# A change to a kernel

A Trainium2 kernel in raw Bass. Each change is traced through the code before it is run; then its result is given, and at the end why.

## The inputs

From the reference program:

~~~python
D_MODEL = 1024
BATCH = 1
SEQ = 512
DEPTH = 1
D_MIX = D_MODEL
D_ATTN = D_MIX // 2
D_SSM = D_MIX - D_ATTN
ATTN_HEADS = 4
ATTN_QK_DIM = D_ATTN // (2 * ATTN_HEADS)
ATTN_V_DIM = D_ATTN // ATTN_HEADS
SSM_GROUP_WIDTH = 16
SSM_GROUPS = D_SSM // SSM_GROUP_WIDTH
SSM_STATE = 64
D_IN_PROJ = 3 * D_ATTN + D_SSM
N_EXPERTS = 32
TOP_K = 4
D_FF = D_MODEL
SWIGLU_LIMIT = 7.0
SWIGLU_ALPHA = 1.702
Q_BLOCK = 128
MOE_BLOCK = 128
RMS_EPS = 1e-6
DT_MIN = 1e-3
DT_MAX = 1e-1
MASK_VALUE = -1e30
D_RNN = 1024
RNN_BLOCKS = 8
RNN_BLOCK_W = D_RNN // RNN_BLOCKS
CONV_W = 4
LRU_C = 8.0
N_HEADS = 8
HEAD_DIM = 128
D_ATTN_2 = N_HEADS * HEAD_DIM
ROT_DIM = HEAD_DIM // 4
ROPE_THETA = 500000.0
DILATED_GROUPS = ((128, 1), (512, 4), (2048, 16))
NEG_INF = -1e30
IN_WIDTHS = (D_RNN, D_RNN, D_ATTN_2, D_ATTN_2, D_ATTN_2, D_ATTN_2, D_MODEL, D_MODEL)
D_IN = sum(IN_WIDTHS)
IN_SPLITS = [int(s) for s in np.cumsum(IN_WIDTHS)[:-1]]
NORM_EPS = 1e-6
_drawn_inputs = setup_inputs
def setup_inputs(seed=0):
    out = dict(first_inputs(seed))
    for name, value in second_inputs(seed + 1).items():
        if name != "x":
            out[name + "_2"] = value
    return out
def setup_inputs(seed=0):
    import zlib
    import numpy as np
    out = dict(_drawn_inputs(seed))
    spreads = {}
    factors = {'b_ada': 2.93,
     'norm1_g': 8.0,
     'lq1': 8.0,
     'lk1': 4.714,
     'lq2': 3.467,
     'lk2': 8.0,
     'subln_g': 7.765,
     'ssm_a_re': 64.0,
     'ssm_a_im': 43.776,
     'ssm_log_dt': 47.08,
     'ssm_b_re': 50.584,
     'ssm_b_im': 58.512,
     'ssm_c_re': 58.192,
     'ssm_c_im': 50.472,
     'b_glu': 8.0,
     'norm2_g': 4.314,
     'b_router': 4.579,
     'b1': 8.0,
     'b2': 8.0,
     'final_g': 5.856,
     'g_norm_2': 8.0,
     'b_mod_2': 6.179,
     'b_gate_2': 46.379,
     'conv_b_2': 8.0,
     'b_a_2': 64.0,
     'b_x_2': 64.0,
     'g_final_2': 8.04}
    for name, (base, spread) in spreads.items():
        noise = np.random.default_rng([zlib.crc32(name.encode()), seed]).standard_normal(out[name].shape)
        drawn = base * np.exp(spread * noise) if base else spread * noise
        out[name] = jnp.asarray(drawn.astype(out[name].dtype))
    for name, factor in factors.items():
        out[name] = (out[name] * factor).astype(out[name].dtype)
    return out
~~~

## The kernel

This version passes the check below. Parts that the changes do not touch are left out, as marked.

~~~python
from contextlib import ExitStack
import numpy as np
import concourse.bass as bass
import concourse.mybir as mybir
from concourse.alu_op_type import AluOpType as ALU
F32 = mybir.dt.float32
I32 = mybir.dt.int32
U32 = mybir.dt.uint32
ACT = mybir.ActivationFunctionType
AX_X = mybir.AxisListType.X
P = 128
S = 512
# ... lines 13 to 23 left out
ROWS_TO = 4
FIXED = 2
# ... lines 26 to 30 left out
PASSES = [(w, at, min(4, GROUPS_OF[w] - 4 * at)) for w in PLACES for at in range(-(-GROUPS_OF[w] // 4))]
# ... lines 32 to 62 left out
HEADS2 = 8
# ... lines 64 to 67 left out
MERGE_PAIRS = [(kind, j) for j in range(KT // 2) for kind in ("g_r", "g_a", "o_r", "o_a")] + [("o", j) for j in range(KT // 2)]
# ... lines 69 to 71 left out
COLS = {}
# ... lines 73 to 78 left out
CONSTS = {}
# ... lines 80 to 85 left out
def program(nc, io):
    with ExitStack() as ctx:
        pe, act, dve, pool, sp = nc.tensor, nc.scalar, nc.vector, nc.gpsimd, nc.sync
        sems, counts = {}, {}
        def sem(name):
            if name not in sems:
                sems[name] = ctx.enter_context(nc.semaphore(name.replace(" ", "_")))
            return sems[name]
# ... lines 94 to 101 left out
        ring = sb("ring", [P, 12, KT, P])
# ... lines 103 to 123 left out
        def col(name, k=0, n=1):
            at = COLS[name][0]
            return cols[:, at + k:at + k + n]
        def const(name, rows=P):
            at, width = CONSTS[name]
            return consts[0:rows, at:at + width]
        identity, ones, causal, dilated = (const(n) for n in ("identity", "ones", "causal", "dilated"))
        used = {"n": 0}
        def cell(n):
            used["n"] += n
            assert used["n"] <= 304
            return small[:, used["n"] - n:used["n"]]
# ... lines 136 to 138 left out
        mod_rows = [ring[:, 11, 4 * n:4 * n + 4, :].rearrange("p k n -> p (k n)") for n in range(2)]
        c_rows = [ring[:, 10 + n, :, :].rearrange("p k n -> p (k n)") for n in range(2)]
# ... lines 141 to 155 left out
        a_re, rho, theta, turn, cos_t, sin_t = (cell(16) for _ in range(6))
        w_re, w_im, w_neg = cell(16), cell(16), cell(16)
        biggest, sums = cell(8), cell(8)
# ... lines 159 to 173 left out
        p_t = ring[:, 8:10, :, :].rearrange("p a k n -> p (a k n)").rearrange("p (k s) -> p k s", k=TT)
        MAP_AT = [[(1, 384), (2, 0), (1, 0), (0, 0)], [(4, 384), (2, 256), (4, 0), (3, 0)]]
        PIECES = [(0, 1), (1, 0), (0, 0), (1, 2), (0, 2), (1, 3), (0, 3), (1, 1)]
        router = c_raw[:, :, :, :].rearrange("p a b c -> p (a b c)").rearrange("p (k n) -> p k n", k=KT)
        slot = [arena[:, 2048 * n:2048 * n + 2048] for n in (0, 1, 2, 3)]
        slot += [ring[:, 4 + 2 * n:6 + 2 * n, :, :].rearrange("p a k n -> p (a k n)") for n in range(4)]
        slot += [arena[:, 2048 * n:2048 * n + 2048] for n in (6, 7, 4, 5, 8, 9, 10, 11)]
        head = ring[:, 0:4, :, :].rearrange("p a k n -> p (a k n)")
# ... lines 182 to 216 left out
        def route(name, rows=P):
            at, width = ROUTE[name]
            return route_sb[0:rows, at:at + width]
# ... lines 220 to 237 left out
        v_sb = arena[:, 0:4096].rearrange("p (h t n) -> p h t n", h=HEADS2, t=TT)
# ... lines 239 to 242 left out
        PAIR_AT, PAIR_LOADED = (5, 7, 0), (16 * 2 * (9 - ROWS_TO), 16 * 2 * (9 - ROWS_TO), 16 * (6 + HEADS2))
        sums_of = [ring[:, 2:5, :, :].rearrange("p a k n -> p (a k n)")[:, 1536 * n:1536 * n + 1536].rearrange("p (a k n) -> p a k n", a=3, k=4) for n in range(2)]
        def four_sums(parts):
            return [part.rearrange("p (k s) -> p k s", k=4) for part in parts]
        h_sums = four_sums([ring[:, n, :, :].rearrange("p k n -> p (k n)") for n in (9, 10, 11)] + [flat[:, 3584:4608]])
# ... lines 248 to 271 left out
        def sync_engine():
            def mod_slabs(g, half):
                return io["mod_slabs"][g * 8 + 4 * half:g * 8 + 4 * half + 4].rearrange("a p (k n) -> p a k n", k=KT)
            def load_mod_half(g, half):
                sp.wait_ge(sem("mod halves used"), MOD_HALVES.index((0, 0)) + 1 if (g, half) == (2, 0) else 2 * g + half)
                sp.dma_start(ring[:, 4:8, :, :], mod_slabs(g, half)).then_inc(sem("slot 4 loaded"), 16)
            def load_slab_of(n):
                if n >= 4:
                    sp.wait_ge(sem("proj slabs used"), n - 3)
                sp.dma_start(ring[:, n % 4, :, :], io["proj_slabs"][n].rearrange("p (k n) -> p k n", k=KT)).then_inc(sem(f"slot {n % 4} loaded"), 16)
# ... lines 282 to 284 left out
            for half in range(2):
                sp.dma_start(ring[:, 4 + 4 * half:8 + 4 * half, :, :], mod_slabs(0, half)).then_inc(sem(f"slot {4 + 4 * half} loaded"), 16)
                sp.dma_start(early[half], mod_slabs(1, half)).then_inc(sem(f"early slabs {half} loaded"), 16)
# ... lines 288 to 298 left out
            def clear_blocks(first, past):
                sp.dma_start(y_rows[PLACE_ROWS + first * ROWS:PLACE_ROWS + past * ROWS, :].rearrange("(b c) d -> c b d", c=ROWS),
                             zeros.unsqueeze(1).to_broadcast([P, past - first, D])).then_inc(sem("y cleared"), 16)
            for n, at in zip(range(8, 11), ((2, 1), (3, 0), (3, 1))):
                load_slab_of(n)
                load_mod_half(*at)
            def load_dots(*numbers):
                for n in numbers:
                    if n < 4:
                        sp.wait_ge(sem("mod halves used"), len(MOD_HALVES))
                    else:
                        sp.wait_ge(sem("dots"), n - 3)
                    sp.dma_start(ring[:, 4 + n % 4, :, :], io["dot_slabs"][n].rearrange("p (k n) -> p k n", k=KT)).then_inc(sem(f"slot {4 + n % 4} loaded"), 16)
# ... lines 312 to 323 left out
            def load_chunk(n, s, e, c):
                sp.dma_start(slot[s], io["w"][e, c]).then_inc(sem(f"weights {s} loaded"), 16)
# ... lines 326 to 354 left out
            sp.wait_ge(sem("proj slabs used"), 24)
# ... lines 356 to 359 left out
            for n in range(SLOTS, len(LOADS)):
# ... lines 361 to 367 left out
                sp.wait_ge(sem("chunks used"), free)
                sp.dma_start(slot[s], source).then_inc(sem(f"weights {s} loaded"), 16)
            sp.wait_ge(sem("chunks used"), STEP[(NP - 1, 7)])
            def load_v(half):
                sp.dma_start(ring[:, 4 + 4 * half:8 + 4 * half, :, :], io["v_slabs"][4 * half:4 * half + 4].rearrange("a p (k n) -> p a k n", k=KT)
                             ).then_inc(sem(f"slot {4 + 4 * half} loaded"), 16)
            load_v(0)
            n_over = sp.value_load(plan_i[0:1, EXPERTS:EXPERTS + 1], min_val=0, max_val=MAXO)
            with sp.Fori(0, TURNS) as turn_at:
                with sp.If(turn_at * TURN < n_over):
                    with sp.Fori(0, TURN) as block:
# ... lines 379 to 382 left out
                        for c in range(CHUNKS):
                            sp.wait_ge(sem("chunks used"), i * CHUNKS + (NP * CHUNKS))
                            sp.sem_inc(sem("held"), 1)
                            sp.dma_start(slot[OVER[c]], io["w"][bass.ds(expert, 1), c].rearrange("e p n -> (e p) n")).then_inc(sem(f"weights {OVER[c]} loaded"), 16)
            sp.wait_ge(sem("x_e kept"), n_over * KT + KT * NP)
            sp.sem_inc(sem("held"), 1)
            sp.wait_ge(sem("chunks used"), n_over * CHUNKS + NP * CHUNKS)
            sp.sem_inc(sem("held"), 1)
            sp.wait_ge(sem("first parts 3 gathered"), 16)
# ... lines 392 to 394 left out
            for s in range(4):
                if s == 3:
                    sp.wait_ge(sem("bias in banks"), len(SPREAD) + TT)
                sp.dma_start(ring[:, s, :, :], io["turn_slabs"][s].rearrange("p (k n) -> p k n", k=KT)).then_inc(sem(f"slot {s} loaded"), 16)
            def load_slab(kind, slot, at):
                sp.dma_start(ring[:, slot, :, :], io[f"{kind}_slabs"][at].rearrange("p (k n) -> p k n", k=KT)).then_inc(sem(f"slot {slot} loaded"), 16)
            sp.wait_ge(sem("v product"), 8)
            load_slab("turn", 4, 4)
            def load_pair(n):
                at = PAIR_AT[n % 3]
                sp.dma_start(ring[:, at:at + 2, :, :].rearrange("p a k n -> p (a k n)"), io["merge_pairs"][n]).then_inc(sem(f"slot {at} loaded"), 16)
# ... lines 406 to 412 left out
            for i in range(1, HEADS2):
                for s in range(5):
                    if s < 2:
                        swap_halves(i - 1, s)
                    sp.wait_ge(sem("turn slabs used"), 5 * (i - 1) + s + 1)
                    load_slab("turn", s, 5 * i + s)
            for s in range(2):
                swap_halves(HEADS2 - 1, s)
            sp.wait_ge(sem("turn slabs used"), 5 * (HEADS2 - 1) + 2)
            load_pair(2)
            for n in range(3, len(MERGE_PAIRS)):
                sp.wait_ge(sem("products"), 7 * (n - 3) + 7)
# ... lines 425 to 429 left out
        def tensor_engine():
# ... lines 431 to 438 left out
            def mod_row(g, half):
                condition = c_act[:, 0:8] if g < 6 else c_act[:, 8:16]
                if g == 0:
                    pe.wait_ge(sem(f"slot {4 + 4 * half} loaded"), 16)
                elif g == 1:
                    pe.wait_ge(sem(f"early slabs {half} loaded"), 16)
                else:
                    pe.wait_ge(sem("slot 4 loaded"), 16 * (2 * g + half - 2))
                bank = pair_bank(("row", g, half))
                weights = ring[:, 4 + 4 * half:8 + 4 * half, :, :] if g == 0 else early[half] if g == 1 else ring[:, 4:8, :, :]
# ... lines 449 to 451 left out
                mm.then_inc(sem("mod halves used"), 1)
            def mod_columns(g, halves=(0, 1)):
# ... lines 454 to 456 left out
                first, past = 4 * halves[0], 4 * halves[-1] + 4
                for n in range(first, past):
                    pe.matmul(bank[:, n:n + 1], row[n // 4][:, (n % 4) * P:(n % 4 + 1) * P], const("four"), start=(n == first), stop=False, skip_group_check=True)
                at = COLS["b_mod"][0] + 8 * g
                mm = pe.matmul(bank[:, first:past], identity, cols[:, at + first:at + past], start=False, stop=True, skip_group_check=True)
                mm.then_inc(sem("mod turned"), 2 if g > 1 else 1)
            def c_row(n):
                for half in range(2):
                    bank = pair_bank(("c", n, half))
                    for k in range(4):
                        at = 8 * n + 4 * half + k
                        mm = pe.matmul(bank[:, k * P:(k + 1) * P], c_act[:, at:at + 1].to_broadcast([P, P]), identity, start=True, stop=True, is_transpose=True, skip_group_check=True)
# ... lines 469 to 474 left out
            def slab_part(n, src, bank, ks):
                for k in ks:
# ... lines 477 to 480 left out
                    mm = pe.matmul(bank, ring[:, n % 4, k, :], src[:, k, :], start=(k == 0), stop=(k == KT - 1))
                return mm
            def slab_product(n, src, bank):
                pe.wait_ge(sem(f"slot {n % 4} loaded"), (n // 4 + 1) * 16)
                slab_part(n, src, bank, range(KT)).then_inc(sem("proj slabs used"), 1)
            def slab(n):
                slab_product(n, h_t, pair_bank(("slab", n)))
# ... lines 488 to 500 left out
            def u_half(s, half):
                if half == 0:
                    pe.wait_ge(sem(f"slot {s} loaded"), 16)
# ... lines 504 to 513 left out
            for s in range(4):
                u_half(s, 1).then_inc(sem("proj slabs used"), 1)
# ... lines 516 to 551 left out
            def scores_of(i):
                q_h, k_h = proj[:, 4 + i, :], proj[:, 8 + i, :]
                pe.wait_ge(sem("pair kept"), kept[("slab", 5 + 3 * i)])
# ... lines 555 to 560 left out
                for m, t in PIECES:
                    bank, at = MAP_AT[m][t]
# ... lines 563 to 565 left out
                    pe.matmul(psum[:, bank, at:at + P * (t + 1)], q_h[rows, t * P:(t + 1) * P], k_h[rows, 0:P * (t + 1)], start=True, stop=True, skip_group_check=True
                              ).then_inc(sem("score"), 1)
            def turn_v(i):
                vt_h = proj[:, 12 + i, :]
                pe.wait_ge(sem("pair kept"), kept[("slab", 6 + 3 * i)])
# ... lines 571 to 594 left out
            slab(4)
            mod_row(2, 0)
            chunk_sums(1)
            slab(5)
            mod_row(2, 1)
            chunk_sums(2)
            slab(6)
# ... lines 602 to 611 left out
            slab(7)
            scores_of(0)
            mod_row(3, 1)
            slab(8)
# ... lines 616 to 618 left out
            slab(9)
            s5_output(1)
            slab(10)
            c_row(1)
            s5_output(2)
            slab(11)
# ... lines 625 to 627 left out
            slab(12)
            turn_v(0)
            slab(13)
# ... lines 631 to 634 left out
            slab(14)
# ... lines 636 to 652 left out
            slab(15)
# ... lines 654 to 660 left out
            def mixed_without_last(n):
                pe.wait_ge(sem(f"slot {n % 4} loaded"), (n // 4 + 1) * 16)
# ... lines 663 to 677 left out
            def square_sum(k, first, last):
                for t in range(TT):
                    mm = pe.matmul(psum[:, 1, t:t + 1], h_t[:, k, t * P:(t + 1) * P], ones[:, 0:1], start=(first and t == 0), stop=last, skip_group_check=True)
                return mm
            for n in range(16, 24):
                if n >= 22:
                    pe.wait_ge(sem("x mixed"), n - 19)
                if n < 19:
                    slab_part(n, proj, psum[:, MIX_AT[n - 16], :], (KT - 1,)).then_inc(sem("proj slabs used"), 1)
# ... lines 687 to 748 left out
            def turn_x(tokens, src, at=0):
                rows = slice(TG * at, TG * at + tokens)
# ... lines 751 to 762 left out
            def up_chunk(groups, c, s):
                tokens = TG * groups
                for g in range(groups):
                    for j in range(4):
                        mm = pe.matmul(psum[32 * j:32 * j + 32, g, :], x_e[:, c * tokens + g * TG:c * tokens + g * TG + TG], slot[s][:, j * S:(j + 1) * S],
                                       start=False, stop=(c == 7), skip_group_check=True)
                mm.then_inc(sem("chunks used"), 1)
            def down_chunk(groups, c, s):
                for half in range(2):
                    for g in range(groups):
                        for j in range(4):
                            mm = pe.matmul(psum[32 * j:32 * j + 32, 6 + g // 2, (g % 2) * 256:(g % 2) * 256 + 256], h_e[:, g * 256 + half * P + 32 * c:g * 256 + half * P + 32 * c + 32],
                                           slot[s][:, half * D + j * 256:half * D + j * 256 + 256], start=(c == 0 and half == 0 and g % 2 == 0), stop=(c == 3 and half == 1), skip_group_check=True)
                mm.then_inc(sem("chunks used"), 1)
            def turn_h(groups):
                for g in range(groups):
                    for half in range(2):
                        at = (2 * g + half) % 4 * P
                        mm = pe.matmul(psum[:, 4 + g // 2, at:at + P], up_a[:, g * 256 + half * P:g * 256 + half * P + P], identity, start=True, stop=True, is_transpose=True, skip_group_check=True)
# ... lines 782 to 885 left out
            def v_rows(t, i):
                if t == 0:
                    pe.wait_ge(sem(f"slot {4 + 4 * i} loaded"), 32 if i else V_LOADED)
                else:
                    pe.wait_ge(sem("v rows kept"), 2 * t + i - 1)
                for k in range(KT):
                    pe.wait_ge(sem("h ready"), 8 + KT * t + k + 1)
                    mm = pe.matmul(psum[:, 4 + i, :], h_t[:, k, t * P:(t + 1) * P], ring[:, 4 * i + 4:4 * i + 8, k, :], start=(k == 0), stop=(k == KT - 1))
# ... lines 894 to 927 left out
            def turn_slab(i, s, bank):
                loaded = 16 * (7 + i) if s < 4 else V_LOADED + 16 * (1 + i)
                pe.wait_ge(sem(f"slot {s} loaded"), loaded)
                for k in range(KT):
                    mm = pe.matmul(psum[:, bank, :], ring[:, s, k, :], h_t[:, k, :], start=(k == 0), stop=(k == KT - 1))
                mm.then_inc(sem("turn slabs used"), 1)
            def product(out, stationary, moving, start=False):
                for k in range(4):
                    mm = pe.matmul(out, stationary[:, k, :], moving[:, k, :], start=(start and k == 0), stop=(k == 3), skip_group_check=True)
                mm.then_inc(sem("products"), 1)
            def pair_tiles(n):
                kind, _ = MERGE_PAIRS[n]
                at = PAIR_AT[n % 3]
                moving, sums = {"g_r": (h_t, h_sums), "g_a": (h_t, h_sums), "o_r": (rnn_out, rnn_sums), "o_a": (attn_out, attn_sums), "o": (merged, h_sums)}[kind]
                return ring[:, at, :, :], ring[:, at + 1, :, :], sums_of[n % 2], moving, sums
            def pair_begun(n):
                kind, j = MERGE_PAIRS[n]
                first, second, mixed, moving, (t1, t2, t3, t4) = pair_tiles(n)
                pe.wait_ge(sem(f"slot {PAIR_AT[n % 3]} loaded"), PAIR_LOADED[n % 3] + 16 * (n // 3 + 1))
# ... lines 947 to 960 left out
                product(block_x, first[:, 0:4, :], moving[:, 0:4, front], True)
                pe.wait_ge(sem("slab sums"), 4 * n + 2)
# ... lines 963 to 971 left out
                product(block_x, first[:, 4:8, :], moving[:, 4:8, front])
                if n:
                    pe.wait_ge(sem("pair steps"), 5 * (n - 1) + U4)
                else:
                    pe.wait_ge(sem("p turned kept"), 16 + 4 * HEADS2)
                product(block_v, mixed[:, 0, :, :], t1, True)
            def pair_ended(n):
                kind, j = MERGE_PAIRS[n]
                first, second, mixed, moving, (t1, t2, t3, t4) = pair_tiles(n)
                pe.wait_ge(sem("slab sums"), 4 * n + 3)
                if n:
                    pe.wait_ge(sem("pair steps"), 5 * (n - 1) + BLOCK_21)
                product(block_q, second[:, 0:4, :], t3, True)
                pe.wait_ge(sem("slab sums"), 4 * n + 4)
# ... lines 986 to 991 left out
                product(block_q, second[:, 4:8, :], t4)
            pe.wait_ge(sem("v rows kept"), 8)
            pe.wait_ge(sem("late tables loaded"), 64)
            for i in range(HEADS2):
# ... lines 996 to 1020 left out
                if i + 1 < HEADS2:
# ... lines 1022 to 1032 left out
            for n in range(1, len(MERGE_PAIRS)):
                pair_begun(n)
                pair_ended(n)
            def token_squares(k, tiles, first=False, last=False):
                for t in tiles:
                    mm = pe.matmul(psum[:, 6, t:t + 1], h_t[:, k, t * P:(t + 1) * P], ones[:, 0:1], start=(first and t == 0), stop=last, skip_group_check=True)
                return mm
            pe.wait_ge(sem("squares added"), 6 + 5)
            token_squares(0, range(TT), first=True)
# ... lines 1042 to 1050 left out
        def scalar_engine():
# ... lines 1052 to 1057 left out
            def from_pair(name, out, func=ACT.Copy, first=0, **how):
# ... lines 1059 to 1061 left out
                act.activation(out, psum[:, 5 + n % 2, first:first + out.shape[-1]], func, **how).then_inc(sem("pair kept"), 1)
            def keep_row(g, half):
# ... lines 1064 to 1066 left out
                act.wait_ge(sem("mod halves used"), MOD_HALVES.index((g, half)) + 1)
                from_pair(("row", g, half), rows[half])
            def keep_columns(g, halves=(0, 1)):
                first, past = 4 * halves[0], 4 * halves[-1] + 4
                act.wait_ge(sem("mod turned"), 2 * g + 2 if g > 1 else MOD_HALVES.index((g, halves[-1])) + 1)
                from_pair(("mod", g, halves[-1]), mods[:, g * 8 + first:g * 8 + past], first=first)
            def keep_slab(n):
                i, kind = (n - 4) // 3, (n - 4) % 3
                act.wait_ge(sem("proj slabs used"), n + 1)
                from_pair(("slab", n), proj[:, 4 + 4 * kind + i, :])
# ... lines 1077 to 1096 left out
            act.activation(cos_t, turn, ACT.Sin)
# ... lines 1098 to 1103 left out
            for s in range(4):
                act.wait_ge(sem("proj slabs used"), s + 1)
# ... lines 1106 to 1242 left out
            def store_y(q):
                groups = PASSES[q][2]
                act.wait_ge(sem("chunks used"), STEP[(q, CHUNKS - 1)])
# ... lines 1246 to 1267 left out
            with act.Fori(0, TURNS) as turn_at:
                with act.If(turn_at * TURN < n_over):
                    with act.Fori(0, TURN) as block:
# ... lines 1271 to 1275 left out
                        act.wait_ge(sem("chunks used"), i * CHUNKS + (NP * CHUNKS + CHUNKS))
# ... lines 1277 to 1299 left out
            act.wait_ge(sem("chunks used"), n_over * CHUNKS + NP * CHUNKS)
# ... lines 1301 to 1324 left out
            for i in range(HEADS2):
                act.wait_ge(sem("turn slabs used"), 5 * i + 1)
# ... lines 1327 to 1329 left out
                act.wait_ge(sem("turn slabs used"), 5 * i + 2)
                act.activation(k_h2, psum[:, 5, :], ACT.Copy).then_inc(sem("qkx kept"), 1)
                act.wait_ge(sem("turn slabs used"), 5 * i + 3)
# ... lines 1333 to 1335 left out
                act.wait_ge(sem("turn slabs used"), 5 * i + 4)
# ... lines 1337 to 1351 left out
                act.wait_ge(sem("turn slabs used"), 5 * i + 5)
# ... lines 1353 to 1356 left out
            def keep_p1(n):
                act.wait_ge(sem("products"), 7 * n + 1)
# ... lines 1359 to 1361 left out
            for n, (kind, j) in enumerate(MERGE_PAIRS):
                keep_p1(n)
                if kind in ("g_r", "g_a"):
                    which = ("g_r", "g_a").index(kind)
                    sig, bias = gate_sig[which], [gates_par[:, which, 2 * j + i:2 * j + i + 1] for i in range(2)]
                    act.wait_ge(sem("products"), 7 * n + 3)
# ... lines 1368 to 1378 left out
                elif kind != "o":
                    act.wait_ge(sem("products"), 7 * n + 3)
# ... lines 1381 to 1390 left out
        def vector_engine():
# ... lines 1392 to 1430 left out
            then(dve.tensor_tensor(neg_lam, exps[:, 25:26], exps[:, 24:25], ALU.subtract))
# ... lines 1432 to 1452 left out
            reduce_angle(theta, turn)
            then(dve.tensor_scalar(turn, theta, -1.0, None, ALU.mult))
            then(dve.tensor_tensor(turn, turn, theta, ALU.min))
            dve.tensor_scalar(turn, turn, PI / 2, None, ALU.add).then_inc(sem("angles"), 1)
# ... lines 1457 to 1464 left out
            then(dve.tensor_tensor(l2_re, l2_re, t16, ALU.subtract))
# ... lines 1466 to 1470 left out
            then(dve.tensor_tensor(lam_re[:, 2:4, :], lam_re[:, 2:4, :], two, ALU.subtract))
# ... lines 1472 to 1474 left out
            def complex_maps(out_a, out_b, raw, factors):
                products(out_a, raw, factors)
                return last_products(out_b, raw, factors)
            def products(out_a, raw, factors):
# ... lines 1479 to 1483 left out
                then(dve.tensor_tensor(out_a, a, b, ALU.subtract))
# ... lines 1485 to 1492 left out
            dve.wait_ge(sem("mod halves used"), MOD_HALVES.index((1, 0)) + 1)
            products(b_pow[:, :, 0, :, :], b_raw, (lam_re, lam_im, lam_re, lam_im))
# ... lines 1495 to 1506 left out
            then(dve.tensor_tensor(f_im, f_im, t16, ALU.subtract))
            then(dve.tensor_tensor(out_re[:, 0, :], f_re, den, ALU.mult))
            then(dve.tensor_tensor(out_im[:, 0, :], f_im, den, ALU.mult))
            for k in range(1, 4):
# ... lines 1511 to 1513 left out
                then(dve.tensor_tensor(re, re, t16, ALU.subtract))
# ... lines 1515 to 1530 left out
            def double():
# ... lines 1532 to 1535 left out
                then(dve.tensor_tensor(w_re, e_re, t16, ALU.subtract))
# ... lines 1537 to 1539 left out
            while n < NC:
                c0, s0 = cos_tab[:, :, 0:n], sin_tab[:, :, 0:n]
                c1, s1 = cos_tab[:, :, n:2 * n], sin_tab[:, :, n:2 * n]
# ... lines 1543 to 1546 left out
                dve.tensor_tensor(s1, s0, wr, ALU.mult)
                then(dve.tensor_tensor(t2, c0, wi, ALU.mult))
                dve.tensor_tensor(c1, c1, t, ALU.subtract)
                then(dve.tensor_tensor(s1, s1, t2, ALU.add))
# ... lines 1551 to 1553 left out
            def states_of(q):
# ... lines 1555 to 1563 left out
                then(dve.tensor_tensor(t2, t2, t3, ALU.subtract))
# ... lines 1565 to 1574 left out
                dve.tensor_tensor(re, t0, t2, ALU.subtract).then_inc(sem("s5 states"), 1)
# ... lines 1576 to 1596 left out
            def masked_head(i):
                for n, (m, t) in ((4, (1, 0)), (4, (1, 2)), (5, (0, 0)), (5, (0, 2)), (6, (1, 3)), (7, (0, 3)), (8, (0, 1)), (8, (1, 1))):
                    bank, at = MAP_AT[m][t]
                    masked(8 * i + n, psum[:, bank, at:at + P * (t + 1)], causal, maps[m][:, TRI[t]:TRI[t + 1]], 4 * m + t)
# ... lines 1601 to 1616 left out
            def dots(first, past):
                for n in range(first, past):
# ... lines 1619 to 1622 left out
                    dve.wait_ge(sem(f"slot {4 + n % 4} loaded"), prior + 16 * (n // 4 + 1))
                    weights = ring[:, 4 + n % 4, :, :].rearrange("p k n -> p (k n)")
                    dve.tensor_tensor_reduce(weights, weights, c_rows[which], 1.0, 0.0, ALU.mult, ALU.add, mods[:, 8 * g + k:8 * g + k + 1]).then_inc(sem("dots"), 1)
                    if k == 7:
                        dve.wait_ge(sem("dots"), n + 1)
                        at = COLS["b_mod"][0] + 8 * g
                        then(dve.tensor_tensor(mods[:, 8 * g:8 * g + 8], mods[:, 8 * g:8 * g + 8], cols[:, at:at + 8], ALU.add))
# ... lines 1630 to 1666 left out
            for k in range(KT):
                dve.wait_ge(sem("proj slabs used"), 16 + k + 1)
# ... lines 1669 to 1699 left out
            then(dve.scalar_tensor_tensor(key, psum[:, 2, 0:EXPERTS], 32.0, route("first"), ALU.mult, ALU.add))
# ... lines 1701 to 1721 left out
            def hot_groups(first, past):
                shape = [P, TT * TOPK, 4 * (past - first)]
                return dve.tensor_tensor(hot_group[:, :, 4 * first:4 * past], route("group")[:, 4 * first:4 * past].unsqueeze(1).to_broadcast(shape), group_of.unsqueeze(2).to_broadcast(shape), ALU.is_equal)
# ... lines 1725 to 1738 left out
            then(dve.tensor_tensor(over, count, room, ALU.subtract))
# ... lines 1740 to 1744 left out
            then(dve.tensor_tensor(starts, ends, over, ALU.subtract))
            then(dve.tensor_scalar(starts, starts, float(ROWS), float(PLACE_ROWS), ALU.mult, ALU.add))
            then(dve.tensor_tensor(shift, starts, room, ALU.subtract))
            then(dve.tensor_tensor(shift, shift, place_row, ALU.subtract))
# ... lines 1749 to 1796 left out
            for q, (w, _, groups) in enumerate(PASSES):
                dve.wait_ge(sem("chunks used"), STEP[(q, 7)])
# ... lines 1799 to 1805 left out
            with dve.Fori(0, TURNS) as turn_at:
                with dve.If(turn_at * TURN < n_over):
                    with dve.Fori(0, TURN) as block:
# ... lines 1809 to 1821 left out
                        dve.wait_ge(sem("chunks used"), i * CHUNKS + (NP * CHUNKS + 8))
                        hidden(4, i + NP, i + UP_READ(NP))
            def add_part(t, k):
                acc = parts[:, t * TOPK, :]
                if t == 0:
                    dve.wait_ge(sem(f"first parts {k} gathered"), 16)
# ... lines 1828 to 1878 left out
            then(dve.tensor_scalar(at_zero, nonzero, 0.0, None, ALU.is_equal))
            then(dve.tensor_scalar(nonzero, at_zero, -1.0, 1.0, ALU.mult, ALU.add))
            reduce_angle(sin_2, cos_2)
            then(dve.tensor_scalar(cos_2, sin_2, -1.0, None, ALU.mult))
            then(dve.tensor_tensor(cos_2, cos_2, sin_2, ALU.min))
            dve.tensor_scalar(cos_2, cos_2, PI / 2, None, ALU.add).then_inc(sem("angles"), 1)
            dve.wait_ge(sem("sines"), 3)
            then(dve.tensor_copy(col("lam", 0, 8), four_softplus))
            then(dve.memset(x_pad[:, 0:3], 0.0))
            dve.wait_ge(sem("scale spread"), TT + 1)
            dve.wait_ge(sem("moe added"), TT)
            for k in range(KT):
                dve.scalar_tensor_tensor(x_t[:, k, :], x_t[:, k, :], col("final_g", k), psum[:, 1, :], ALU.mult, ALU.mult).then_inc(sem("x normed"), 1)
            dve.wait_ge(sem("x normed"), KT)
            dve.wait_ge(sem("v rows kept"), 8)
            for i in range(HEADS2):
                for n, t_h in enumerate((q_h2, k_h2)):
                    dve.wait_ge(sem("q swapped" if n == 0 else "k swapped"), 32 * (i + 1))
                    then(dve.tensor_tensor(halves[n], halves[n], sin_2, ALU.mult))
                    then(dve.tensor_tensor(t_h[0:ROT, :], t_h[0:ROT, :], cos_2, ALU.mult))
                    dve.tensor_tensor(t_h[0:ROT, :], t_h[0:ROT, :], halves[n], ALU.add).then_inc(sem("roped"), 1)
                    dve.wait_ge(sem("roped"), 2 * i + n + 1)
                dve.wait_ge(sem("qkx kept"), 3 * i + 3)
                if i:
                    dve.wait_ge(sem("rnn gate"), 2 * i)
                then(dve.tensor_scalar(xc, x_pad[:, 3:3 + S], all_par[:, 3, i:i + 1], all_par[:, 4, i:i + 1], ALU.mult, ALU.add))
                for j in (2, 1, 0):
                    ins = dve.scalar_tensor_tensor(xc, x_pad[:, j:j + S], all_par[:, j, i:i + 1], xc, ALU.mult, ALU.add)
                    if j:
                        then(ins)
                ins.then_inc(sem("conv"), 1)
                dve.wait_ge(sem("z_rnn sig"), i + 1)
                dve.tensor_tensor(zr_s, zr_s, psum[:, 7, :], ALU.mult).then_inc(sem("z_rnn"), 1)
                for t in range(TT):
                    masked(32 + 4 * i + t + 1, psum[:, t, 0:P * (t + 1)], dilated, scores[:, TRI[t]:TRI[t + 1]], t)
                dve.wait_ge(sem("masked"), 32 + 4 * i + TT)
                dve.tensor_scalar(biggest[:, 0:4], biggest[:, 0:4], -P ** -0.5, None, ALU.mult).then_inc(sem("row max"), 1)
                dve.wait_ge(sem("exps"), 32 + 4 * i + 4)
                then(dve.reciprocal(inverse[:, 0:4], sums[:, 0:4]))
                for t in range(TT):
                    part = scores[:, TRI[t]:TRI[t + 1]]
                    ins = dve.tensor_scalar(part, part, inverse[:, t:t + 1], None, ALU.mult)
                ins.then_inc(sem("p normal"), 1)
                dve.wait_ge(sem("a made"), 2 * i + 2)
                dve.wait_ge(sem("conv"), i + 1)
                dve.wait_ge(sem("z_rnn"), i + 1)
                then(dve.tensor_tensor(a_g, a_g, nonzero, ALU.mult))
                then(dve.scalar_tensor_tensor(tanh_g, a_g, 1.0, tanh_g, ALU.add, ALU.mult))
                then(dve.tensor_tensor(tanh_g, tanh_g, nonzero, ALU.mult))
                then(dve.tensor_tensor(tanh_g, tanh_g, at_zero, ALU.add))
                then(dve.tensor_tensor(i_g, i_g, xc, ALU.mult))
                then(dve.tensor_tensor(i_g, i_g, tanh_g, ALU.mult))
                dve.tensor_tensor_scan(b_g, a_g, i_g, 0.0, ALU.mult, ALU.add).then_inc(sem("decayed"), 1)
                dve.wait_ge(sem("decayed"), i + 1)
                dve.tensor_tensor(rnn_out[:, i, :], b_g, zr_s, ALU.mult).then_inc(sem("rnn gated"), 1)
                dve.wait_ge(sem("z_attn sig"), i + 1)
                dve.tensor_tensor(za_s, za_s, psum[:, 6, :], ALU.mult).then_inc(sem("z_attn gated"), 1)
# ... lines 1936 to 1941 stand in the diff
                dve.tensor_tensor(u2, block_x2, p1_kept, ALU.add).then_inc(sem("pair steps"), 1)
            def u4_of(n):
                dve.wait_ge(sem("products"), 7 * n + 4)
                dve.wait_ge(sem("pair steps"), 5 * n + U2)
                dve.tensor_tensor(u4, block_v, u2, ALU.add).then_inc(sem("pair steps"), 1)
                dve.wait_ge(sem("pair steps"), 5 * n + U4)
            def block(n, products, out, bank, u):
                dve.wait_ge(sem("products"), 7 * n + products)
                dve.tensor_tensor(out, bank, u, ALU.add).then_inc(sem("pair steps"), 1)
            for n, (kind, j) in enumerate(MERGE_PAIRS[:16]):
                out = gate_sig[("g_r", "g_a").index(kind)] if kind in ("g_r", "g_a") else y_pair
                u2_of(n)
                u4_of(n)
                block(n, 5, out[:, 1, back], block_q, u4)
                block(n, 6, out[:, 0, back], block_w, u4)
                if kind in ("o_r", "o_a"):
                    which, before = ("o_r", "o_a").index(kind), 2 * j + (1 if kind == "o_a" else 0)
                    sig, other = gate_sig[which], gate_sig[1 - which]
                    for half, part in enumerate((back, front)):
                        if part == front:
                            block(n, 7, out[:, 1, front], block_q, u2)
                            dve.wait_ge(sem("pair steps"), 5 * n + BLOCK_21)
                            dve.wait_ge(sem("x bank kept"), P1_KEPT(n) + 1)
                        else:
                            dve.wait_ge(sem("pair steps"), 5 * n + BLOCK_12)
                            dve.wait_ge(sem("rnn gate sig"), 2 * HEADS2 + 6 * j + 3 * which + 3)
                        dve.tensor_tensor(sig[:, :, part], sig[:, :, part], out[:, :, part], ALU.mult).then_inc(sem("y gated"), 1)
                        if kind == "o_a":
                            dve.wait_ge(sem("y gated"), 2 * before + half + 1)
                            dve.tensor_tensor(merged[:, 2 * j:2 * j + 2, part], sig[:, :, part], other[:, :, part], ALU.add).then_inc(sem("merged"), 1)
                            if j == 3:
                                dve.wait_ge(sem("merged"), 2 * j + half + 1)
                                dve.wait_ge(sem("moving sums"), 16)
                                t1, t2, t3, t4 = (t[:, 2:4, :] for t in h_sums)
                                if part == back:
                                    dve.tensor_tensor(t2, merged[:, 6:8, back], t1, ALU.subtract).then_inc(sem("last merged sums"), 1)
                                    dve.tensor_tensor(t3, merged[:, 6:8, back], merged[:, 2:4, back], ALU.subtract).then_inc(sem("last merged sums"), 1)
                                else:
                                    dve.wait_ge(sem("last merged sums"), 1)
# ... lines 1981 to 1986 stand in the diff
                if kind != "o":
                    continue
                u2_of(n)
                dve.wait_ge(sem("products"), 7 * n + 3)
                dve.scalar_tensor_tensor(x_t[:, 2 * j, front], block_x, mods[:, 64 + 2 * j:65 + 2 * j], x_t[:, 2 * j, front], ALU.mult, ALU.add).then_inc(sem("x mixed"), 1)
                u4_of(n)
                for step_made, products, i, part, bank, u in ((BLOCK_22, 5, 1, back, block_q, u4), (BLOCK_12, 6, 0, back, block_w, u4), (BLOCK_21, 7, 1, front, block_q, u2)):
# ... lines 1994 to 1999 stand in the diff
            dve.wait_ge(sem("x mixed"), 8 + 16)
            for k in range(KT):
                dve.scalar_tensor_tensor(x_t[:, k, :], x_t[:, k, :], col("g_final", k), psum[:, 0, :], ALU.mult, ALU.mult).then_inc(sem("out made"), 1)
        def gpsimd_engine():
            pool.wait_ge(sem("mod turned"), MOD_HALVES.index((1, 1)) + 1)
            pool.memset(zeros, 0.0).then_inc(sem("zeros set"), 1)
            def gather(rows, index, n):
                pool.indirect_dma_start(out=x_g[n][0:rows, :], out_offset=None, in_=h_rows, in_offset=bass.IndirectOffsetOnAxis(ap=index, axis=0),
                                       bounds_check=S - 1, oob_is_err=False).then_inc(sem(f"x gathered {n}"), 16)
            pool.wait_ge(sem("rows found"), 1)
            for half in range(2):
                pool.wait_ge(sem(f"row {half} stored"), 32)
            for q in range(NP):
                if q == SOON:
                    pool.wait_ge(sem("rows found"), 2)
                if q >= 2:
                    pool.wait_ge(sem("x turned"), q - 1)
                gather(ROWS, row_i[:, q:q + 1], q % 2)
            n_over = pool.value_load(plan_i[0:1, EXPERTS:EXPERTS + 1], min_val=0, max_val=MAXO)
            with pool.Fori(0, TURNS) as turn_at:
                with pool.If(turn_at * TURN < n_over):
                    with pool.Fori(0, TURN) as block:
                        i = turn_at * TURN + block
                        pool.wait_ge(sem("block rows"), i + 1)
                        pool.sem_inc(sem("held"), 1)
                        pool.wait_ge(sem("x turned"), i + NP)
                        pool.sem_inc(sem("held"), 1)
                        gather(ROWS, block_row[:, 0:1], 0)
            pool.wait_ge(sem("chunks used"), n_over * CHUNKS + NP * CHUNKS)
            pool.sem_inc(sem("held"), 1)
            pool.wait_ge(sem("y 0 stored"), n_over * 64 + 64 * ((NP + 1) // 2))
            pool.sem_inc(sem("held"), 1)
            pool.wait_ge(sem("y 1 stored"), 64 * (NP // 2))
            for n in range(TT * TOPK):
                pool.indirect_dma_start(out=parts[:, n, :], out_offset=None, in_=y_rows, in_offset=bass.IndirectOffsetOnAxis(ap=slot_i[:, n:n + 1], axis=0)
                                        ).then_inc(sem(f"parts {n // TOPK} gathered" if n >= TOPK else f"first parts {n} gathered"), 16)
            def moving_sums(made, src, sums):
                t1, t2, t3, t4 = sums
                pool.tensor_tensor(t1, src[:, 0:4, back], src[:, 0:4, front], ALU.subtract).then_inc(sem("moving sums"), 1)
                pool.tensor_tensor(t3, src[:, 4:8, back], src[:, 0:4, back], ALU.subtract).then_inc(sem("moving sums"), 1)
                pool.wait_ge(sem("moving sums"), made + 1)
                pool.tensor_tensor(t2, src[:, 4:8, back], t1, ALU.subtract).then_inc(sem("moving sums"), 1)
                pool.wait_ge(sem("moving sums"), made + 3)
                pool.tensor_tensor(t4, src[:, 4:8, front], t2, ALU.subtract).then_inc(sem("moving sums"), 1)
            def slab_sums(n):
# ... lines 2045 to 2054 stand in the diff
                pool.tensor_tensor(second[:, 0:4, :], first[:, 0:4, :], second[:, 0:4, :], ALU.subtract).then_inc(sem("slab sums"), 1)
                pool.wait_ge(sem("slab sums"), 4 * n + 2)
                pool.tensor_tensor(s4, first[:, 4:8, :], s2, ALU.subtract).then_inc(sem("slab sums"), 1)
            pool.wait_ge(sem("h ready"), 8 + KT * TT)
            pool.wait_ge(sem("v product"), 8)
            moving_sums(0, h_t, h_sums)
            slab_sums(0)
            slab_sums(1)
            pool.wait_ge(sem("rnn gated"), 8)
# ... lines 2064 to 2071 stand in the diff
            pool.tensor_tensor(t1, merged[:, 0:4, back], merged[:, 0:4, front], ALU.subtract).then_inc(sem("moving sums"), 1)
            pool.tensor_tensor(t3[:, 0:2, :], merged[:, 4:6, back], merged[:, 0:2, back], ALU.subtract).then_inc(sem("moving sums"), 1)
            pool.wait_ge(sem("moving sums"), 13)
# ... lines 2075 to 2082 stand in the diff
                    pool.wait_ge(sem("squares added"), 6 + n)
                pool.tensor_tensor(h_t[:, 0, :], h_t[:, 0, :], h_t[:, k, :], ALU.add).then_inc(sem("squares added"), 1)
        kept = {}
        sync_engine()
        tensor_engine()
        scalar_engine()
        vector_engine()
        gpsimd_engine()
ROUTE = {}
for _name, _width in (("group", 4 * NP), ("token", TT * TOPK), ("place_row", P), ("room", P), ("first", EXPERTS), ("first_col", 1), ("row_order", TG)):
    ROUTE[_name] = (sum(w for _, w in ROUTE.values()), _width)
NROUTE = sum(w for _, w in ROUTE.values())
def route_table():
    out = np.zeros((P, NROUTE), np.float32)
    def put(name, value):
        at, width = ROUTE[name]
        out[:value.shape[0], at:at + width] = value
    e = np.arange(EXPERTS)
    first = np.where(e < FIXED, 1e5 * (FIXED - e), EXPERTS - 1 - e)
    put("group", np.broadcast_to([FIRST_GROUP[q] + g - AT_GROUP[q] if 0 <= g - AT_GROUP[q] < PASSES[q][2] else -1 for q in range(NP) for g in range(4)], (P, 4 * NP)))
    put("row_order", np.broadcast_to([7 * (b % 4) + b // 4 if b < 28 else b for b in range(TG)], (P, TG)))
    put("token", np.repeat(np.arange(TT)[None, :] * P + np.arange(P)[:, None], TOPK, 1) - NOWHERE)
    put("place_row", np.array([[FIRST_GROUP[FIRST_PASS[w]] * TG] * P for w in range(EXPERTS)]))
    put("room", np.array([[GROUPS_OF[w] * TG] * P for w in range(EXPERTS)]))
    put("first", np.broadcast_to(first, (P, EXPERTS)))
    put("first_col", np.tile(first, 4)[:, None])
    return out
def expert_weights(w1, w2):
    up = w1.reshape(EXPERTS, KT, P, 2, 4, 256).transpose(0, 1, 2, 4, 3, 5).reshape(EXPERTS, KT, P, 2 * FF)
    down = w2.reshape(EXPERTS, 4, 2, P, D).transpose(0, 1, 3, 2, 4).reshape(EXPERTS, 4, P, 2 * D)
    return np.ascontiguousarray(np.concatenate([up, down], 1))
def slabs(w):
    k, n = w.shape
    return np.ascontiguousarray(w.reshape(k // P, P, n // P, P).transpose(2, 1, 0, 3)).reshape(n // P, P, k)
def by_partition(v):
    return np.ascontiguousarray(v.reshape(-1, P).T)
def constants():
    out = np.zeros((P, NCONSTS), np.float32)
    def put(name, value):
        at, width = CONSTS[name]
        out[:value.shape[0], at:at + width] = value
    p, f = np.arange(P)[:, None], np.arange(S)[None, :]
    put("identity", np.eye(P))
    put("ones", np.ones((P, P)))
    put("before", (p < np.arange(P)[None, :]) * 1.0)
    ahead = S - P + p - f
    put("causal", np.where(ahead >= 0, 0.0, MASKED))
    many = sum(((ahead >= 0) & (ahead % d == 0) & (ahead <= w)).astype(int) for w, d in DILATIONS)
    put("dilated", np.where(many > 0, np.log(np.maximum(many, 1)) * np.sqrt(P), MASKED))
    half = ROT // 2
    put("sign", np.where(p % ROT < half, -1.0, 1.0))
    put("inv_freq", (500000.0 ** (-np.arange(0, ROT, 2, dtype=np.float32) / ROT)).astype(np.float32)[np.arange(P) % half][:, None])
    e = np.arange(EXPERTS)
    put("four", (p % 32 == 0) * 1.0)
    put("expert", np.broadcast_to(e, (P, EXPERTS)) * 1.0)
    put("partition", p * 1.0)
# ... lines 2139 to 2143 left out
def layout(a):
# ... lines 2145 to 2172 left out
    x_r, z_r, q, k, v, z_a, g_r, g_a = (slabs(w2in[:, n * D:(n + 1) * D]) for n in range(8))
    o_r, o_a, o_o = slabs(a["w_out_rnn_2"][0]), slabs(a["w_out_attn_2"][0]), slabs(a["w_o_2"][0])
    out = {
# ... lines 2176 to 2180 left out
        "mod_slabs": slabs(w_ada)[0:8 * ROWS_TO],
        "dot_slabs": f(np.concatenate([w_ada, a["w_mod_2"][0]], 1).T[ROWS_TO * D:]).reshape(-1, P, D),
        "proj_slabs": np.concatenate([slabs(au), slabs(aq), slabs(mix_rows)]),
# ... lines 2184 to 2189 left out
        "merge_pairs": f(np.stack([{"g_r": g_r, "g_a": g_a, "o_r": o_r, "o_a": o_a, "o": o_o}[kind][2 * j:2 * j + 2].transpose(1, 0, 2).reshape(P, 2 * D) for kind, j in MERGE_PAIRS])),
# ... lines 2191 to 2207 left out
~~~

## The check

Each version is built for the chip and then run in the instruction-level simulator with its race detector on. The run must end, and the outputs must be finite and agree with the reference within bounds. A version can fail by a data race, a semaphore race, a deadlock, NaN or inf, wrong values, a read of memory that it has not written, or a refusal by the build. The simulator fills memory that was never written with NaN and refuses most reads of bytes that still belong to an earlier tile.

## Change 1, to the kernel above

~~~diff
--- before.py
+++ after.py
@@ -1936,6 +1936,18 @@
                 dve.wait_ge(sem("z_attn gated"), i + 1)
                 dve.wait_ge(sem("head out"), 4 + i + 1)
                 dve.tensor_tensor(attn_out[:, i, :], psum[:, 7, :], za_s, ALU.mult).then_inc(sem("head gated"), 1)
+            def slab_sums(n):
+                at = PAIR_AT[n % 3]
+                first, second, (s1, s2, s4) = ring[:, at, :, :], ring[:, at + 1, :, :], (sums_of[n % 2][:, a, :, :] for a in range(3))
+                dve.wait_ge(sem(f"slot {PAIR_AT[n % 3]} loaded"), PAIR_LOADED[n % 3] + 16 * (n // 3 + 1))
+                dve.wait_ge(sem("slab sums"), 4 * n)
+                dve.wait_ge(sem("products"), 7 * (n - 2) + 7)
+                dve.tensor_tensor(s1, second[:, 0:4, :], second[:, 4:8, :], ALU.add).then_inc(sem("slab sums"), 1)
+                dve.wait_ge(sem("slab sums"), 4 * n + 1)
+                dve.tensor_tensor(s2, s1, first[:, 0:4, :], ALU.subtract).then_inc(sem("slab sums"), 1)
+                dve.tensor_tensor(second[:, 0:4, :], first[:, 0:4, :], second[:, 0:4, :], ALU.subtract).then_inc(sem("slab sums"), 1)
+                dve.wait_ge(sem("slab sums"), 4 * n + 2)
+                dve.tensor_tensor(s4, first[:, 4:8, :], s2, ALU.subtract).then_inc(sem("slab sums"), 1)
             def u2_of(n):
                 dve.wait_ge(sem("products"), 7 * n + 2)
                 dve.wait_ge(sem("x bank kept"), P1_KEPT(n))
@@ -1981,6 +1993,7 @@
                                     dve.tensor_tensor(t4, merged[:, 6:8, front], t2, ALU.subtract).then_inc(sem("last merged sums"), 1)
                 else:
                     block(n, 7, out[:, 1, front], block_q, u2)
+                slab_sums(n + 2)
             def mixed(k, part, y):
                 dve.scalar_tensor_tensor(x_t[:, k, part], y, mods[:, 64 + k:65 + k], x_t[:, k, part], ALU.mult, ALU.add).then_inc(sem("x mixed"), 1)
             for n, (kind, j) in enumerate(MERGE_PAIRS):
@@ -1994,6 +2007,8 @@
                     block(n, products, y_pair[:, i, part], bank, u)
                     dve.wait_ge(sem("pair steps"), 5 * n + step_made)
                     mixed(2 * j + i, part, y_pair[:, i, part])
+                if n + 2 < len(MERGE_PAIRS):
+                    slab_sums(n + 2)
             dve.wait_ge(sem("norm root"), 3)
             dve.reciprocal(last_scale, last_std).then_inc(sem("tile scale"), 1)
             dve.wait_ge(sem("scale spread"), TT + 2)
@@ -2045,10 +2060,7 @@
                 at = PAIR_AT[n % 3]
                 first, second, (s1, s2, s4) = ring[:, at, :, :], ring[:, at + 1, :, :], (sums_of[n % 2][:, a, :, :] for a in range(3))
                 pool.wait_ge(sem(f"slot {PAIR_AT[n % 3]} loaded"), PAIR_LOADED[n % 3] + 16 * (n // 3 + 1))
-                if n >= 2:
-                    pool.wait_ge(sem("products"), 7 * (n - 2) + 7)
-                else:
-                    pool.wait_ge(sem("turn slabs used"), 5 * (HEADS2 - 1) + 4 + n)
+                pool.wait_ge(sem("turn slabs used"), 5 * (HEADS2 - 1) + 4 + n)
                 pool.tensor_tensor(s1, second[:, 0:4, :], second[:, 4:8, :], ALU.add).then_inc(sem("slab sums"), 1)
                 pool.wait_ge(sem("slab sums"), 4 * n + 1)
                 pool.tensor_tensor(s2, s1, first[:, 0:4, :], ALU.subtract).then_inc(sem("slab sums"), 1)
@@ -2064,8 +2076,6 @@
             moving_sums(4, rnn_out, rnn_sums)
             pool.wait_ge(sem("head gated"), 8)
             moving_sums(8, attn_out, attn_sums)
-            for n in range(2, 16):
-                slab_sums(n)
             t1, t2, t3, t4 = h_sums
             pool.wait_ge(sem("products"), 7 * 14)
             pool.wait_ge(sem("merged"), 6)
@@ -2075,8 +2085,6 @@
             pool.tensor_tensor(t2[:, 0:2, :], merged[:, 4:6, back], t1[:, 0:2, :], ALU.subtract).then_inc(sem("moving sums"), 1)
             pool.wait_ge(sem("moving sums"), 15)
             pool.tensor_tensor(t4[:, 0:2, :], merged[:, 4:6, front], t2[:, 0:2, :], ALU.subtract).then_inc(sem("moving sums"), 1)
-            for n in range(16, len(MERGE_PAIRS)):
-                slab_sums(n)
             for n, (k, squares_made) in enumerate(((1, 4), (2, 8), (3, 8), (4, 12), (5, 12))):
                 pool.wait_ge(sem("norm squares"), 16 + squares_made)
                 if n:
~~~

### Trace

1. The diff, hunk by hunk.
 - Hunk 1 adds `slab_sums(n)` on the Vector engine: four `tensor_tensor` instructions over `ring[:, at]`, `ring[:, at+1]` and `sums_of[n % 2]`. They use the slot semaphores, "products" and "slab sums".
 - Hunk 2 calls `slab_sums(n + 2)` at the end of each of the first 16 merge iterations (n = 0..15).
 - Hunk 3 calls it at the end of "o" iterations while `n + 2 < len(MERGE_PAIRS)`.
 - Hunk 4 reduces the GpSimd version's wait to the "turn slabs used" form, which is the n < 2 case.
 - Hunks 5 and 6 remove GpSimd's `slab_sums` for 2..15 and for 16 onward. `slab_sums(0)` and `slab_sums(1)` stay there.

2. Coverage. `MERGE_PAIRS` has 4 x 4 + 4 = 20 entries, since `COLS`-independent code uses `[:16]` for the gated kinds and `j == 3` as the last j. The first loop makes slabs 2..17. In the second loop n = 16 and 17 make 18 and 19; for 18 and 19, `n + 2 < 20` is false; n < 16 leaves through `continue`. With 0 and 1 on GpSimd, each number is made exactly once, in rising order.

3. "slab sums" now has two incrementing engines. Can a Vector increment stand in for a GpSimd one? GpSimd takes the count from 0 to 8. Vector's first call is n = 2, and `dve.wait_ge(sem("slab sums"), 4 * n)` waits for 8, the full GpSimd total. GpSimd's own waits are at most 6 (n = 1). The PE's waits for pairs 0 and 1 are at most 8. No Vector increment can help meet any of them, so every value has one source.

4. Inside one Vector call, n = 2. s1 brings 9; the wait for 9 precedes s2, which reads s1, and precedes the overwrite of `second[:, 0:4, :]`, which s1 read. s2 brings 10 and the overwrite 11. The wait for 10 precedes s4, which reads s2; s4 brings 12. The Trainium skill on VectorE says the DRAIN does not make a same-engine read-after-write safe, so these waits are needed, and both are there. Could the overwrite's increment meet the wait for 10 before s2's? The skill's text on PSUM calls the VectorE queue strict FIFO, and s2 is ahead of the overwrite with equal element counts. The overwrite also touches neither s1 nor s2.

5. Does a call overwrite sums still being read? `sums_of[0]` for n = 2 was last read by pair 0. `wait_ge(sem("products"), 7 * (n - 2) + 7)` waits for 7, pair 0's last product. For n = 9 it is 56, past pair 7, which used `sums_of[1]`. For n = 19 it is 126, past pair 17. The Vector engine has already met the same count in its seventh-product `block`, so the wait also cannot stall the queue.

6. Are the slabs loaded? For n = 2 the slot is `PAIR_AT[2]` = 0, with threshold 16 * 14 + 16 = 240; sync's `load_pair(2)` follows `turn slabs used` 37. For n = 3 the slot is 5 again, loaded after `products` 7 * 0 + 7 = 7. For n = 19 the load waits for 7 * 16 + 7 = 119, while the call runs after 126. The reload of pair n + 3 into the same slot waits for pair n's last product, and pair n's PE code waits for `slab sums` 4 * n + 4. The reload therefore follows every Vector read and write of the old slab.

7. Deadlock? The PE's pair n + 1 needs sums made at the end of Vector iteration n - 1. That iteration needs products of pair n - 1 only. For n = 0, Vector ends iteration 0 after product 7 and then makes slab 2; the PE meanwhile runs pair 1 on GpSimd's sums. For pair 19 the sums come at the end of iteration 17. Each dependency points backwards, so no cycle forms among these lines. Waiting for 8 in the first call needs GpSimd's `slab_sums(1)`, which needs `turn slabs used` 35 + 4 + 1 = 40, all made in the head loop.

8. The waits removed from GpSimd. Before `t1` of `h_sums` is overwritten the code still has `pool.wait_ge(sem("products"), 7 * 14)` and `merged` 6. Value 98 covers pair 13, the last g_a reader of `h_sums`. `merged` 6 covers j = 0..2, which are tiles 0..5, exactly those read. At n = 15 Vector waits for `moving sums` 16, whose needs (98 and `merged` 6, met by n = 13 and n = 11) lie behind it. No hang there.

9. The tail. `slab_sums(19)` used to hold the squares loop behind `products` 126. Now `norm squares` 16 + 4 alone opens the first add into `h_t[:, 0, :]`. That add reads squares 0 and 1 that this count announces, and later adds use `squares added` 6 + n. PE reads of `h_t` by g pairs ended by pair 13. The addition's inputs are themselves what the count covers, so the lost wait is not carrying the order.

10. A subtler loss: did the PE rely on GpSimd's `slab_sums(2)` following `moving_sums(4, rnn_out, ...)` and `moving_sums(8, attn_out, ...)`? Pair 2 (o_r) reads `rnn_sums`, and pair 3 (o_a) reads `attn_sums`. In the old order, slab sum 9 came after both sets on GpSimd's queue; now it comes from Vector, which has waited on neither. The PE would need its own wait on "moving sums" at 8 and 12. The printed parts of `pair_begun` and `pair_ended` show none, but the lines between the slot wait and the first products are left out, and `kind` is unpacked there for a use that is not printed. These lines decide; they are not printed.

11. The same question for pair 16, which reads the rewritten `h_sums`. `slab_sums(16)` now runs at the end of iteration 14, before Vector's wait for `moving sums` 16. But tiles 2:4 of `h_sums` t2..t4 come from Vector after that wait, announced by "last merged sums". Vector already wrote them before the change, so an order on that semaphore carries GpSimd's earlier parts too. The PE line that takes it is again among those left out.

12. Legality and names. All operands start at partition 0 of SBUF, so no quadrant mismatch arises; dtypes are the same as before. `ring`, `sums_of`, `PAIR_AT` and `PAIR_LOADED` are defined in the enclosing scope. The loop variable `products` does not matter because the new function uses the semaphore's string name. No space is added.

13. Weighing. No printed line gives a fault: counts, reload order, buffer reuse and liveness all close. The riskiest new access is the first Vector overwrite of `sums_of` and of `second`, closed by the waits for `slab sums` 4 * n and `products` 7 * (n - 2) + 7. The remaining doubt is a data race on `rnn_sums` or `attn_sums`, if the PE has no wait of its own on "moving sums". The counted increments of that semaphore make such a wait likely. The forecast is a pass.

Verdict before the run: it passes the check (chance of passing: 76 in 100).

### Result

The version passed the check. It also gave the right result on a Trainium2 chip.

## Why change 1 passed

A near version failed with a semaphore race:

~~~text
SemaphoreRace: DVE (I-17166) increments semaphore 223:slab_sums from 8 to 9 and is not ordered after Pool (I-17930)'s wait for it >= 5, which can be met by Pool (I-17928) (incremented it to 5) and also by this update: on hardware the wait may pass after either.
~~~

From that version to this one:

~~~diff
--- before.py
+++ after.py
@@ -1941,4 +1941,5 @@
                 first, second, (s1, s2, s4) = ring[:, at, :, :], ring[:, at + 1, :, :], (sums_of[n % 2][:, a, :, :] for a in range(3))
                 dve.wait_ge(sem(f"slot {PAIR_AT[n % 3]} loaded"), PAIR_LOADED[n % 3] + 16 * (n // 3 + 1))
+                dve.wait_ge(sem("slab sums"), 4 * n)
                 dve.wait_ge(sem("products"), 7 * (n - 2) + 7)
                 dve.tensor_tensor(s1, second[:, 0:4, :], second[:, 4:8, :], ALU.add).then_inc(sem("slab sums"), 1)
~~~

The easiest thing to break was the "slab sums" count, which two engines now raise. GpSimd takes it from 0 to 8 for pairs 0 and 1, with waits at 1, 2, 5 and 6; Vector raises it from 9 on.

The line that holds is `dve.wait_ge(sem("slab sums"), 4 * n)`. At n = 2 it waits for 8. Only GpSimd can supply that, and its eighth increment is issued after its waits for 5 and 6. So no Vector increment can meet a GpSimd wait.

The near version lacks this line. There Vector waits for its slab load and for `products` 7, the last product of pair 0. The printed PE waits for pair 0 reach "slab sums" 4 at most, so nothing orders Vector after GpSimd's work on pair 1. The message shows this: DVE I-17166, likely the s1 of n = 2, raises 8 to 9 and is not ordered after Pool I-17930's wait for 5, which Pool I-17928 was to meet. That run had already counted 8; the missing order is the fault.

The race in the message is an increment that is ordered neither after the wait nor after the increments that the wait counted; either order would make it safe. In the kernel before the change all printed increments of "slab sums" were on GpSimd, so the count could not mix.

The trace in hindsight. The forecast was right. Step 3 decided it: the wait for 8 needs all GpSimd increments, whose own waits go no higher than 6.

Step 7 is false in "That iteration needs products of pair n - 1 only": printed lines also wait on "x bank kept", the slab load and, at n = 15, `moving sums` 16.

Step 13 credits "`slab sums` 4 * n" with closing a buffer overwrite. For `sums_of` the `products` wait does that, and for `second` the slab load; the "slab sums" wait guards the count, as the near run shows.

Steps 10 and 11 rested on left-out lines, step 9 partly so. The pass settles their doubts for the checker.

To carry over. When part of a counted sequence moves to a second engine, check that its first increment is ordered, for each wait on the first engine's counts, whichever engine waits, after that wait or after the increments that it counted. A wait for the full count of the first engine gives this. A wait on consumers of earlier items, here `products`, need not cover this.
